# A change to a kernel

A Trainium2 kernel in raw Bass. Each change is traced through the code before it is run; then its result is given, and at the end why.

## The inputs

From the reference program:

~~~python
D_MODEL = 1024
BATCH = 1
SEQ = 512
DEPTH = 2
N_CONV_LAYERS = DEPTH // 2
N_ATTN_LAYERS = DEPTH - N_CONV_LAYERS
CONV_WIDTH = 31
HEAD_DIM = 64
N_Q_HEADS = D_MODEL // HEAD_DIM
N_KV_HEADS = 4
GQA_GROUP = N_Q_HEADS // N_KV_HEADS
WINDOW = 128
ROPE_THETA = 10000.0
N_EXPERTS = 16
N_GROUPS = 4
EXPERTS_PER_GROUP = N_EXPERTS // N_GROUPS
TOP_K = 2
D_EXPERT = D_MODEL // 2
EXPERT_BLOCK = 256
LN_EPS = 1e-5
NEG_INF = -1e30
DEEPNORM_ALPHA = (2.0 * DEPTH) ** 0.25
DEEPNORM_BETA = (8.0 * DEPTH) ** -0.25
kernel_name = "yoco_conformer_swa_sink_grouped_moe"
_drawn_inputs = setup_inputs
def setup_inputs(seed: int = 0) -> dict:
    key = jax.random.key(seed)
    ks = iter(jax.random.split(key, 32))
    f32 = jnp.float32
    def nrm(shape, scale):
        return jax.random.normal(next(ks), shape, f32) * scale
    D, E, F = D_MODEL, N_EXPERTS, D_EXPERT
    nA, nB = N_CONV_LAYERS, N_ATTN_LAYERS
    kvd = N_KV_HEADS * HEAD_DIM
    inp = {}
    inp['x'] = jax.random.normal(next(ks), (BATCH, SEQ, D), f32)
    inp['positions'] = jnp.broadcast_to(jnp.arange(SEQ, dtype=jnp.int32), (BATCH, SEQ))
    inp['conv_w1'] = nrm((nA, D, 2 * D), D ** -0.5)
    inp['conv_b1'] = nrm((nA, 2 * D), 0.02)
    inp['conv_dw'] = nrm((nA, CONV_WIDTH, D), CONV_WIDTH ** -0.5)
    inp['conv_dwb'] = nrm((nA, D), 0.02)
    inp['conv_ln_g'] = 1.0 + nrm((nA, D), 0.02)
    inp['conv_ln_b'] = nrm((nA, D), 0.02)
    inp['conv_w2'] = nrm((nA, D, D), D ** -0.5 * DEEPNORM_BETA)
    inp['conv_b2'] = nrm((nA, D), 0.02)
    inp['kv_w'] = jnp.concatenate([nrm((D, kvd), D ** -0.5),
                                   nrm((D, kvd), D ** -0.5 * DEEPNORM_BETA)], axis=1)
    inp['kv_b'] = nrm((2 * kvd,), 0.02)
    inp['attn_wq'] = nrm((nB, D, N_Q_HEADS * HEAD_DIM), D ** -0.5)
    inp['attn_bq'] = nrm((nB, N_Q_HEADS * HEAD_DIM), 0.02)
    inp['attn_sinks'] = nrm((nB, N_Q_HEADS), 1.0)
    inp['attn_wo'] = nrm((nB, N_Q_HEADS * HEAD_DIM, D), D ** -0.5 * DEEPNORM_BETA)
    inp['attn_bo'] = nrm((nB, D), 0.02)
    inp['router_w'] = nrm((D, E), D ** -0.5)
    inp['router_b'] = nrm((E,), 0.01)
    inp['moe_w_gate'] = nrm((DEPTH, E, D, F), D ** -0.5)
    inp['moe_w_up'] = nrm((DEPTH, E, D, F), D ** -0.5)
    inp['moe_w_down'] = nrm((DEPTH, E, F, D), F ** -0.5 * DEEPNORM_BETA)
    inp['ln_g'] = 1.0 + nrm((DEPTH, 2, D), 0.02)
    inp['ln_b'] = nrm((DEPTH, 2, D), 0.02)
    return inp
def setup_inputs(seed=0):
    import zlib
    import numpy as np
    out = dict(_drawn_inputs(seed))
    spreads = {}
    factors = {'conv_b1': 3.088,
     'conv_ln_g': 2.805,
     'conv_ln_b': 4.327,
     'kv_b': 3.937,
     'attn_bq': 44.364,
     'attn_sinks': 8.0}
    for name, (base, spread) in spreads.items():
        noise = np.random.default_rng([zlib.crc32(name.encode()), seed]).standard_normal(out[name].shape)
        drawn = base * np.exp(spread * noise) if base else spread * noise
        out[name] = __import__('jax').numpy.asarray(drawn.astype(out[name].dtype))
    for name, factor in factors.items():
        out[name] = (out[name] * factor).astype(out[name].dtype)
    return out
~~~

## The kernel

This version passes the check below. Parts that the changes do not touch are left out, as marked.

~~~python
import math
from contextlib import ExitStack
import concourse.bass as bass
from concourse import mybir
F32 = mybir.dt.float32
BF16 = mybir.dt.bfloat16
I32 = mybir.dt.int32
U32 = mybir.dt.uint32
ALU = mybir.AluOpType
ACT = mybir.ActivationFunctionType
AX = mybir.AxisListType
P = 128
D = 1024
S = 512
T = S // P
KD = D // P
CW = 31
HD = 64
HH = HD // 2
NQ = D // HD
NKV = 4
GQ = NQ // NKV
KVD = NKV * HD
E = 16
# ... lines 25 to 28 left out
CAP = 64
# ... lines 30 to 46 left out
def two_pi_parts():
    parts, rest = [], TWO_PI
    for bits in (6, 15, 24):
        part = math.floor(rest * 2.0 ** bits) / 2.0 ** bits
        parts.append(part)
        rest -= part
    return parts + [rest]
MAGIC = 1.5 * 2 ** 23
def trunk(nc, x_in, positions, conv_w1, conv_b1, conv_dw, conv_dwb, conv_ln_g, conv_ln_b,
# ... lines 56 to 63 left out
    with ExitStack() as ctx:
# ... lines 65 to 155 left out
        kr = view(2048, NKV, 2, HD)
        tq = [view(2560 + i * 256, 256) for i in range(2)]
        kT = view(3072, NKV, S)
# ... lines 159 to 162 left out
        oT = [view(11264 + i * D, KD, P) for i in range(2)]
# ... lines 164 to 174 left out
        yg = [[[slots[pair[t // 2]][:, (2 * (t % 2) + j) * D:(2 * (t % 2) + j + 1) * D] for j in range(2)]
               for t in range(T)] for pair in yg_slots]
# ... lines 177 to 193 left out
        ps = ctx.enter_context(nc.psum_tensor("ps", [P, 8, 512], F32))
# ... lines 195 to 277 left out
        s_firstx = sem("s_firstx")
        s_xp = sem("s_xp")
        s_diag = sem("s_diag")
        s_sum = sem("s_sum")
        s_rope = sem("s_rope")
        s_sin = sem("s_sin")
        s_ropeT = sem("s_ropeT")
        s_wkv = sem("s_wkv")
        s_wq = [sem(f"s_wq{i}") for i in range(2)]
        s_wo = [sem(f"s_wo{i}") for i in range(2)]
        bank_full = [sem(f"bank_full{i}") for i in range(3)]
        bank_read = [sem(f"bank_read{i}") for i in range(3)]
        s_kr = sem("s_kr")
        s_qr = sem("s_qr")
        s_S = sem("s_S")
        s_ss = sem("s_ss")
        s_negm = sem("s_negm")
        s_ex = sem("s_ex")
        s_pn = sem("s_pn")
        s_PTt = sem("s_PTt")
        s_PT = sem("s_PT")
        s_O = sem("s_O")
        s_oT = sem("s_oT")
        s_xb = sem("s_xb")
        s_out = sem("s_out")
        block = ctx.enter_context(nc.Block())
        w1_src = conv_w1[0].rearrange("(p k) (h n) -> p k h n", k=KD, h=2)
        w2_src = conv_w2[0].rearrange("(j p) n -> p j n", p=P)
        kv_src = kv_w.rearrange("(p k) n -> p k n", k=KD)
        wq_src = attn_wq[0].rearrange("(p k) n -> p k n", k=KD)
        wo_src = attn_wo[0].rearrange("(k p) n -> p k n", p=P)
        gate_src = moe_w_gate.rearrange("l e (p k) f -> p (l e) (k f)", k=KD)
        up_src = moe_w_up.rearrange("l e (p k) f -> p (l e) (k f)", k=KD)
# ... lines 311 to 325 stand in the diff
                pe.wait_ge(bank_read[bank - 5], n - 1)
        def full(eng, u):
            bank, n = place[u]
            eng.wait_ge(bank_full[bank - 5], n)
            return bank
        def taken(eng, u):
            bank, n = place[u]
            eng.wait_ge(bank_read[bank - 5], n)
        DWG = SHIFTS * (KD - DVE_TILES)
        wdw = wring[:, 0, 0:ROUNDS * DWG * GRP].rearrange("p (r g n) -> p r g n", r=ROUNDS, g=DWG)
        FIT = KD * F // REPW
        def shifted(c, q):
            slot_of, at = divmod(SHIFTS * (c - DVE_TILES) + q, FIT)
            return wring[:, 1 + slot_of, at * REPW:(at + 1) * REPW]
        def replicate(eng, c, shifts):
            eng.wait_ge(s_glu, c + 1)
            for s in shifts:
                for q in range(SHIFTS):
                    eng.dma_start(shifted(c, q)[s * GRP:(s + 1) * GRP, :],
                                  hpad[q * GRP:(q + 1) * GRP, c, s:s + REPW]).then_inc(s_rep[c - DVE_TILES], 16)
        def slot(i, *dims):
            v = wring[:, i, :]
            if len(dims) == 1:
                return v.rearrange("p (k n) -> p k n", k=dims[0])
            return v.rearrange("p (k h n) -> p k h n", k=dims[0], h=dims[1])
        def in_register(eng, reg, value):
            if isinstance(value, int):
                return value
            eng.reg_mov(reg, value)
            return eng.snap(reg, min_val=0, max_val=1 << 16)
        @block.sync
        def _(sp):
            def conv_in(c, n):
                at = P * (c % 2)
                for h in range(2):
                    sp.dma_start(slot(c // 2, KD, 2)[:, :, h, at:at + P * n],
# ... lines 362 to 367 left out
            for i in range(2):
                sp.dma_start(slot(4 + i, 4), w2_src[:, 4 * i:4 * i + 4, :]).then_inc(s_w2[i], 16)
            def weights(l, m):
                e, kind = divmod(m, 3)
                r = ring_order[l][m % RING]
                if kind == 2:
                    sp.dma_start(slots[r].rearrange("p (h n) -> p h n", h=2), down_src[:, E * l + e, :, :]
                                 ).then_inc(s_ring[r], 16)
                else:
                    sp.dma_start(slots[r], (gate_src, up_src)[kind][:, E * l + e, :]).then_inc(s_ring[r], 16)
            def consumed(l, m):
                e, kind = divmod(m, 3)
                sp.wait_ge(s_dn if kind == 2 else s_gud, E * l + e + 1)
# ... lines 381 to 398 left out
            sp.dma_start(slot(0, KD), kv_src).then_inc(s_wkv, 16)
            consumed(0, 3 * E - 7)
            sp.dma_start(slot(1, KD), wq_src[:, :, 0:512]).then_inc(s_wq[0], 16)
            consumed(0, 3 * E - 6)
            sp.dma_start(slot(2, KD), wq_src[:, :, 512:1024]).then_inc(s_wq[1], 16)
            sp.wait_ge(s_yg[T - 1], 32)
            consumed(0, 3 * E - 5)
            sp.dma_start(slot(3, KD), wo_src[:, :, 0:512]).then_inc(s_wo[0], 16)
            consumed(0, 3 * E - 2)
            sp.dma_start(slot(4, KD), wo_src[:, :, 512:1024]).then_inc(s_wo[1], 16)
            consumed(0, 3 * E - 1)
            weights(1, 0)
            full(sp, ("KV", T - 1))
            weights(1, 1)
            full(sp, ("Q0", T - 1))
            weights(1, 2)
            full(sp, ("Q1", T - 1))
            weights(1, 3)
            full(sp, ("W0", T - 1))
            weights(1, 4)
            full(sp, ("W1", T - 1))
# ... lines 420 to 429 left out
        def _(pe):
# ... lines 431 to 457 left out
            for c in range(KD):
# ... lines 459 to 463 left out
                w = slot(c // 2, KD, 2)
# ... lines 465 to 505 left out
            def stage_c(t):
# ... lines 507 to 512 left out
                for h in range(2):
                    for c in range(KD):
# ... lines 515 to 521 left out
                        last = pe.matmul(ps[:, 4 + h, :], hc[t % 2][:, c, :],
                                         slot(4 + c // 4, 4)[:, c % 4, h * 512:(h + 1) * 512],
# ... lines 524 to 647 left out
            def sums():
# ... lines 649 to 652 left out
                for t in range(T):
# ... lines 654 to 663 left out
                    def kept(first):
                        for i in range(2):
                            pe.wait_ge(s_yc, DEPTH * E - 1 + i)
                            for h in range(2):
                                part = slice(h * CAP, (h + 1) * CAP)
                                last = pe.matmul(halves[h], picksT[part, i, t * P:(t + 1) * P], ysb[i][part, :],
# ... lines 670 to 678 left out
            def experts(l):
                M0 = E * l
                def loaded(e, kind):
                    m = 3 * e + kind
                    r = ring_order[l][m % RING]
                    pe.wait_ge(s_ring[r], 16 * (3 * E // RING * l + m // RING + 1))
                    return slots[r].rearrange("p (k n) -> p k n", k=4 if kind == 2 else KD)
# ... lines 686 to 709 left out
                        pe.wait_ge(s_yc, e + M0)
                    down_products(4, hT[b], w, s_dn)
                def extras(e):
                    n = pe.value_load(extra[0:1, l, bass.ds(e, 1)], min_val=0, max_val=XBLK)
                    with pe.If(n > 0):
                        with pe.Fori(0, n):
                            now = pe.snap(g, min_val=1, max_val=4096)
                            pe.wait_ge(s_oxgT, now + 1)
                            quarter_products(5, (loaded(e, 0), loaded(e, 1)), s_ogate)
                            pe.wait_ge(s_oh, now)
                            pe.transpose(ps[:, 3, P:2 * P], ident[:, :], ident[:, :])
                            for c in range(2):
                                tr = pe.transpose(ps[:, 3, 2 * c * XROWS:2 * (c + 1) * XROWS], hhx[:, c::2],
                                                  ident[upper_half, upper_half])
                            tr.then_inc(s_oht, 1)
                            pe.wait_ge(s_ohTc, now)
                            w = loaded(e, 2)
                            pe.wait_ge(s_oyc, now)
                            quarter_down(7, w, s_od)
                            pe.reg_add(g, g, 1)
                for e in range(E):
                    if l == 1 and 8 <= e < 10:
                        turn_picks(e - 8)
                    stage_g(e, e % 2)
                    if e:
                        stage_h(e - 1, 1 - e % 2)
                    stage_u(e, e % 2)
                    if e:
                        stage_y(e - 1, 1 - e % 2)
                    else:
                        pe.wait_ge(s_xgT, M0 + 2)
                        pe.wait_ge(s_extra, l + 1)
                    extras(e)
# ... lines 743 to 750 stand in the diff
                    taken(pe, ("W0", t))
                    taken(pe, ("W1", t))
                elif kind in ("Xa", "Da"):
                    pe.wait_ge(s_ln, (T if kind == "Xa" else 2 * T) + t + 1)
                if kind in ("Xa", "Xb", "Da", "Db"):
                    j0 = 0 if kind[1] == "a" else 4
                    for j in range(4):
                        last = pe.transpose(ps[:, bank, j * P:(j + 1) * P], x_sb[:, t, j0 + j::KD], ident[:, :])
                elif kind in ("KV", "Q0", "Q1"):
                    taken(pe, ("Xa", t))
                    taken(pe, ("Xb", t))
                    w = {"KV": s_wkv, "Q0": s_wq[0], "Q1": s_wq[1]}[kind]
                    pe.wait_ge(w, 16)
                    at = {"KV": 0, "Q0": 1, "Q1": 2}[kind]
                    for k in range(KD):
                        last = pe.matmul(ps[:, bank, :], xTt[:, k, :], slot(at, KD)[:, k, :],
                                         start=(k == 0), stop=(k == KD - 1))
                elif kind == "KT":
                    pe.wait_ge(s_kr, t + 1)
                    for j in range(NKV):
                        last = pe.transpose(ps[:, bank, j * P:(j + 1) * P],
                                            kr[:, j, :, :].rearrange("p a b -> p (a b)"), ident[:, :])
                elif kind in ("QTa", "QTb"):
                    h = "ab".index(kind[2])
                    pe.wait_ge(s_qr, 2 * t + h + 1)
                    for j in range(4):
                        i = 8 * h + 2 * j
                        last = pe.transpose(ps[:, bank, j * P:(j + 1) * P],
                                            qr[:, i:i + 2, :].rearrange("p a b -> p (a b)"), ident[:, :])
                elif kind in ("W0", "W1"):
                    h = int(kind[1])
# ... lines 782 to 789 stand in the diff
                    last = rank_products(1, t, bank)
                else:
                    taken(pe, ("Da", t))
                    taken(pe, ("Db", t))
                    if t == T - 1:
                        pe.wait_ge(s_rwg, 2)
                    for k in range(KD):
                        last = pe.matmul(ps[:, bank, 0:E], xTt[:, k, :], (rwg if t == T - 1 else rw)[:, k, :],
                                         start=(k == 0), stop=(k == KD - 1))
                last.then_inc(bank_full[bank - 5], 1)
            def scores(t, kh):
                n = NKV * t + kh
                lo = 0 if t else P
                if kh == 0:
                    taken(pe, ("KT", t))
                    taken(pe, ("QTa", t))
                if kh == 2:
                    taken(pe, ("QTb", t))
                if n >= 1:
                    pe.wait_ge(s_ss, n)
                for j in range(2):
                    for r in range(2):
                        part = slice(r * HD, (r + 1) * HD)
                        last = pe.matmul(ps[:, r, j * 256 + lo:j * 256 + 256], qT[t % 2][part, 2 * kh + j, :],
                                         kT[part, kh, (t - 1) * P + lo:(t + 1) * P], start=True, stop=True)
                last.then_inc(s_S, 1)
            def turn(t, kh):
                n = NKV * t + kh
                pe.wait_ge(s_pn, n + 1)
                if n >= 1:
                    pe.wait_ge(s_PT, n)
                for i in range(GQ):
                    for s in range(0 if t else 1, 2):
                        last = pe.transpose(ps[:, 2 + i // 2, ((2 * i + s) % 4) * P:((2 * i + s) % 4 + 1) * P],
                                            pr[n % 2][:, i, s * P:(s + 1) * P], ident[:, :])
                last.then_inc(s_PTt, 1)
            def values(t, kh):
                n = NKV * t + kh
                pe.wait_ge(s_PT, n + 1)
                if n >= 1:
                    pe.wait_ge(s_oT, n)
                s0 = 0 if t else 1
                pt = PT.rearrange("p (r j s) n -> p r j s n", r=2, s=2)
                for s in range(s0, 2):
                    for r in range(2):
# ... lines 835 to 841 stand in the diff
                unit(u)
            for t in range(T):
                scores(t, 0)
                for kh, (early, late) in enumerate(fillers(t)):
                    for u in early:
                        unit(u)
                    if kh:
                        values(t, kh - 1)
                    for u in late:
                        unit(u)
# ... lines 852 to 860 stand in the diff
                if u[0] in "ER" and u[1] == T - 1:
                    idle(1, 8 if u[0] == "E" else 4)
            first_products(1, 24, T * KD)
            experts(1)
            sums()
        @block.vector
        def _(dve):
            done = [0]
            g = ctx.enter_context(dve.register("dve_extra"))
            r_dve = ctx.enter_context(dve.register("dve_r"))
            dve.reg_mov(g, 1)
            def own(ins):
                done[0] += 1
                ins.then_inc(s_dc, 1)
                dve.wait_ge(s_dc, done[0])
            dve.memset(dw_a.rearrange("p s c -> p (s c)"), 0.0).then_inc(s_dwzero, 1)
            for t in range(T):
                dve.wait_ge(s_x0T, t + 1)
                for h in range(2):
                    ins = dve.tensor_copy(xT[:, 4 * h:4 * h + 4, t * P:(t + 1) * P],
                                          ps[:, 2 * (t % 2) + h, :].rearrange("p (j n) -> p j n", j=4))
                ins.then_inc(s_xTd, 1)
            dve.wait_ge(s_b2, 16)
            own(dve.tensor_scalar(resrow, resrow, 1.0 / ALPHA, None, ALU.mult))
            for t in range(T):
                ins = dve.tensor_tensor(x_sb[:, t, :], x_sb[:, t, :], resrow, ALU.add)
            own(ins)
            dve.wait_ge(s_prT, 1)
            dve.tensor_copy(prmT[:, :], ps[:, 5, 0:NPRM])
            dve.tensor_copy(posT[:, :], ps[:, 5, 64:64 + T])
            dve.tensor_copy(wrep, ps[:, 5, P:P + ROUNDS * SHIFTS * (KD - DVE_TILES)])
            dve.wait_ge(s_pool0, 2)
            dve.tensor_reduce(fold, ident[:, :].rearrange("p (s j) -> p j s", s=SHIFTS), AX.X, ALU.add)
# ... lines 894 to 953 left out
            def norm_x(t, n, l, which, turned=None, pieces=1):
# ... lines 955 to 961 left out
                for i in range(pieces):
                    part = slice(i * D // pieces, (i + 1) * D // pieces)
                    dve.scalar_tensor_tensor(out=xt[:, part], in0=xt[:, part], scalar=rstd[:, n:n + 1],
                                             in1=lnrow[:, which, 1, part], op0=ALU.mult, op1=ALU.add).then_inc(s_ln, 1)
# ... lines 966 to 999 left out
            def places(l, t, bank):
                if l == 0:
                    dve.wait_ge(s_rank, t + 1)
                if t == T - 1:
                    dve.tensor_copy(cntf[:, 0, :], ps[:, bank, E:2 * E])
                taken_from = s_rankc if l == 0 else bank_read[bank - 5]
                dve.tensor_tensor(r2[:, :, :], onehot[:, :, t, :], ps[:, bank, 0:E].unsqueeze(1).to_broadcast([P, 2, E]),
                                  ALU.mult).then_inc(taken_from, 1)
                if l == 0:
                    dve.wait_ge(s_rankc, t + 1)
                else:
                    taken(dve, ("R", t))
                dve.tensor_reduce(place_f[:, :, t], r2[:, :, :], AX.X, ALU.add)
                with nc.allow_low_precision(reason="places are whole numbers below 2 ** 13"):
                    dve.tensor_reduce(place_i[:, :, t], r2[:, :, :], AX.X, ALU.add).then_inc(s_place, 1)
            def first_picks(l, t):
                if l == 0 and t == 0:
                    dve.wait_ge(s_xinit, 32)
                dve.wait_ge(s_place, T * l + t + 1)
                own(dve.tensor_scalar(firsts[:, t, :], first_rows[:, :], place_f[:, 0, t:t + 1], None, ALU.is_equal))
                dve.scalar_tensor_tensor(out=firsts[:, t, :], in0=first_rows[:, :], scalar=place_f[:, 1, t:t + 1],
                                         in1=firsts[:, t, :], op0=ALU.is_equal, op1=ALU.add).then_inc(s_first, 1)
# ... lines 1022 to 1040 left out
            for t in range(T):
                if t >= 2:
                    places(0, t - 2, 7)
                    first_picks(0, t - 2)
# ... lines 1045 to 1048 left out
                if t == T - 1:
                    def turned():
                        places(0, T - 2, 7)
# ... lines 1052 to 1055 left out
                    first_picks(0, T - 2)
# ... lines 1057 to 1065 left out
            places(0, T - 1, 7)
            first_picks(0, T - 1)
            table(0)
            def experts(l):
                M0 = E * l
                W0 = 7 * l
# ... lines 1072 to 1074 left out
                def copy_t(e, eh, b, later):
                    arrived = in_register(dve, r_dve, 16 * QUADS * (eh + W0))
# ... lines 1077 to 1123 left out
            def pick(part):
                if part == 0:
                    dve.wait_ge(s_kept, 1)
                elif part < 3:
                    for t in range(2 * part - 2, 2 * part):
# ... lines 1129 to 1132 left out
                elif part == 3:
                    own(dve.tensor_reduce(hit, hits, AX.X, ALU.add))
                    own(dve.tensor_tensor(gate_far, gate_w[:, :, :], hit, ALU.subtract))
                elif part == 4:
# ... lines 1137 to 1151 left out
                                                 op0=ALU.mult, op1=ALU.add))
                    norm_x(t, n + t, 1, 1, pieces=2 if t == T - 1 else 1)
            def combine(l, n):
                dve.wait_ge(s_xal, T * (l + 1))
                for t in range(T):
                    y0, y1 = yg[l][t]
                    dve.wait_ge(s_yg[t], 32 * (l + 1))
                    own(dve.scalar_tensor_tensor(out=x_sb[:, t, :], in0=y1, scalar=gate_w[:, 1, t:t + 1],
                                                 in1=x_sb[:, t, :], op0=ALU.mult, op1=ALU.add))
                    dve.wait_ge(s_y0g, T * l + t + 1)
                    dve.tensor_tensor(x_sb[:, t, :], x_sb[:, t, :], y0, ALU.add).then_inc(s_cmb, 1)
                    dve.wait_ge(s_cmb, T * l + t + 1)
                    norm_x(t, n + t, l, 1)
            experts(0)
            combine(0, n)
            n += T
            dve.wait_ge(s_ropeT, 1)
            dve.wait_ge(s_rows1, 16 * 2)
            def rotate(t, src, heads, dst, tmp):
                cs = cosb[:, t, :].unsqueeze(1).to_broadcast([P, heads, HH])
                sn = sinb[:, t, :].unsqueeze(1).to_broadcast([P, heads, HH])
                lo, hi = src[:, :, 0:HH], src[:, :, HH:HD]
                ta = tmp[0].rearrange("p (h d) -> p h d", h=heads)
                tb = tmp[1].rearrange("p (h d) -> p h d", h=heads)
                dve.tensor_tensor(ta, lo, cs, ALU.mult)
                own(dve.tensor_tensor(tb, hi, sn, ALU.mult))
                own(dve.tensor_tensor(dst[0], ta, tb, ALU.subtract))
                dve.tensor_tensor(ta, hi, cs, ALU.mult)
                own(dve.tensor_tensor(tb, lo, sn, ALU.mult))
                return dve.tensor_tensor(dst[1], ta, tb, ALU.add)
            def norm_tile(t, n):
                if t == 0:
                    dve.wait_ge(s_rows3, 16 * 3)
# ... lines 1185 to 1190 stand in the diff
            def take(u, n):
                kind, t = u
                if kind == "E":
# ... lines 1194 to 1202 stand in the diff
                    if t >= 1:
                        full(dve, ("KT", t - 1))
                    dve.tensor_tensor(v_sb[:, t, :], ps[:, bank, KVD:2 * KVD], kvrow[:, KVD:2 * KVD], ALU.add)
                    dve.tensor_tensor(k_sb, ps[:, bank, 0:KVD], kvrow[:, 0:KVD], ALU.add
                                      ).then_inc(bank_read[bank - 5], 1)
                    taken(dve, u)
                    own(rotate(t, k_sb.rearrange("p (h d) -> p h d", h=NKV), NKV,
                               (kr[:, :, 0, 0:HH], kr[:, :, 0, HH:HD]), tk))
                    dve.tensor_copy(kr[:, :, 1, :], kr[:, :, 0, :]).then_inc(s_kr, 1)
                elif kind in ("Q0", "Q1"):
                    h = int(kind[1])
                    if t >= 1:
                        full(dve, ("QT" + "ab"[h], t - 1))
                    dve.tensor_tensor(q_sb, ps[:, bank, :], bqrow[:, h * 512:(h + 1) * 512], ALU.add
                                      ).then_inc(bank_read[bank - 5], 1)
                    taken(dve, u)
                    part = qr[:, 8 * h:8 * h + 8, :]
                    rotate(t, q_sb.rearrange("p (h d) -> p h d", h=8), 8,
                           (part[:, :, 0:HH], part[:, :, HH:HD]), tq).then_inc(s_qr, 1)
                elif kind in ("W0", "W1"):
                    h = int(kind[1])
                    dve.wait_ge(s_xb, t + 1)
                    half_x = x_sb[:, t, h * 512:(h + 1) * 512]
                    dve.scalar_tensor_tensor(out=half_x, in0=half_x, scalar=ALPHA, in1=ps[:, bank, :],
                                             op0=ALU.mult, op1=ALU.add).then_inc(bank_read[bank - 5], 1)
                    if h == 1 and t == T - 1:
                        norm_tile(t, n)
                else:
                    places(1, t, bank)
                    first_picks(1, t)
            def soft(t, kh):
                m = NKV * t + kh
                lo = 0 if t else P
                dve.wait_ge(s_S, m + 1)
                if m >= 2:
                    dve.wait_ge(s_PTt, m - 1)
                sc = ps[:, 0:2, :].rearrange("p a (j s) -> p (a j) s", j=2)[:, :, lo:256]
                sv = pr[m % 2][:, :, lo:256]
                dve.scalar_tensor_tensor(out=sv, in0=sc, scalar=1.0 / math.sqrt(HD),
                                         in1=mask[:, lo:256].unsqueeze(1).to_broadcast([P, GQ, 256 - lo]),
                                         op0=ALU.mult, op1=ALU.add).then_inc(s_ss, 1)
                dve.wait_ge(s_ss, m + 1)
                gq = slice(kh * GQ, (kh + 1) * GQ)
                own(dve.tensor_reduce(mxs[:, gq], sv, AX.X, ALU.max))
                sk = sinkb[:, gq].rearrange("p (j r) -> p r j", r=2)
                mx = mxs[:, gq].rearrange("p (r j) -> p r j", r=2)
                own(dve.tensor_tensor(mx, mx, sk, ALU.max))
                dve.tensor_tensor(exs[:, 0, gq].rearrange("p (r j) -> p r j", r=2), sk, mx, ALU.subtract)
                dve.tensor_scalar(negm[:, gq], mxs[:, gq], -1.0, None, ALU.mult).then_inc(s_negm, 1)
            def normed_probs(t, kh):
                m = NKV * t + kh
                lo = 0 if t else P
                gq = slice(kh * GQ, (kh + 1) * GQ)
                dve.wait_ge(s_ex, m + 1)
                own(dve.tensor_tensor(den[:, gq], den[:, gq], exs[:, 1, gq], ALU.add))
                own(dve.reciprocal(rden[:, gq], den[:, gq]))
                sv = pr[m % 2][:, :, lo:256]
                dve.tensor_tensor(sv, sv, rden[:, gq].unsqueeze(2).to_broadcast([P, GQ, 256 - lo]), ALU.mult
                                  ).then_inc(s_pn, 1)
            for u in first_units:
                take(u, n)
# ... lines 1264 to 1269 stand in the diff
                    for u in early + late:
# ... lines 1271 to 1277 stand in the diff
            table(1)
            experts(1)
            dve.wait_ge(s_rows2, 16 * 2)
            combine_last(n)
        @block.scalar
        def _(act):
            g = ctx.enter_context(act.register("act_extra"))
            act.reg_mov(g, 1)
            nth = ctx.enter_context(act.register("act_nth"))
            act.sem_inc(s_oyc, 1)
            act.sem_inc(s_oy, 16 * QUADS)
            for t in range(T):
                act.dma_start(x_sb[:, t, :], x_rows[:, t, :]).then_inc(s_x[t], 16)
            act.dma_start(prm[PB1:PB1 + 16, :], conv_b1.rearrange("a (j p) -> (a j) p", p=P)).then_inc(s_small, 16)
            act.dma_start(prm[PDWB:PDWB + KD, :], conv_dwb.rearrange("a (j p) -> (a j) p", p=P)).then_inc(s_small, 16)
            act.dma_start(prm[PGAM:PGAM + KD, :], conv_ln_g.rearrange("a (j p) -> (a j) p", p=P)).then_inc(s_small, 16)
            act.dma_start(prm[PBET:PBET + KD, :], conv_ln_b.rearrange("a (j p) -> (a j) p", p=P)).then_inc(s_small, 16)
            taken_cols = slice(0, P * DVE_TILES)
            act.dma_start(dw_r[0:16, taken_cols], conv_dw[0, 0:16, taken_cols]).then_inc(s_small, 16)
            act.dma_start(dw_r[16:CW, taken_cols], conv_dw[0, 16:CW, taken_cols]).then_inc(s_small, 16)
            act.dma_start(pos_i[:, :], positions.rearrange("a (t p) -> (a t) p", p=P)).then_inc(s_small, 16)
            act.wait_ge(s_dwzero, 1)
            groups = SHIFTS * (KD - DVE_TILES)
            for r in range(ROUNDS):
                n = min(SHIFTS, CW - SHIFTS * r)
                act.dma_start(dw_a[groups * r:groups * (r + 1), 0:n, :],
                              conv_dw[0, SHIFTS * r:SHIFTS * r + n, P * DVE_TILES:].rearrange("s (g c) -> g s c", c=GRP)
                              ).then_inc(s_dwload, 16)
            act.dma_start(resrow, conv_b2[0].partition_broadcast(P)).then_inc(s_b2, 16)
            def norm_rows(l, w, signal):
                act.dma_start(lnrow[:, w, 0, :], ln_g[l, w].partition_broadcast(P)).then_inc(signal, 16)
                act.dma_start(lnrow[:, w, 1, :], ln_b[l, w].partition_broadcast(P)).then_inc(signal, 16)
            def later_loads():
# ... lines 1311 to 1315 left out
                for l in range(DEPTH):
                    for w, src in enumerate((ln_g, ln_b)):
# ... lines 1318 to 1365 left out
            def permuted(l, t):
                act.wait_ge(s_ln, 2 * T * l + t + 1)
                act.activation(x_perm[l][t], x_sb[:, t, :].rearrange("p (j k) -> p k j", k=KD), ACT.Copy).then_inc(s_xp, 1)
            silu_conv(0)
            for t in range(T):
# ... lines 1371 to 1374 left out
                if t == T - 2:
                    permuted(0, 0)
                    permuted(0, 1)
            permuted(0, T - 2)
            normed(T - 1)
            permuted(0, T - 1)
# ... lines 1381 to 1386 left out
            def experts(l):
# ... lines 1388 to 1425 left out
                for i in range(2):
                    for a, bank in enumerate(FIRST_BANKS[l]):
# ... lines 1428 to 1455 left out
            def take(u):
                kind, t = u
                into = {"Xa": xTt[:, 0:4, :], "Xb": xTt[:, 4:8, :], "Da": xTt[:, 0:4, :], "Db": xTt[:, 4:8, :],
                        "KT": kT[:, :, t * P:(t + 1) * P], "QTa": qT[t % 2][:, 0:4, :],
                        "QTb": qT[t % 2][:, 4:8, :]}.get(kind)
                if kind == "E" and t == T - 1:
                    act.wait_ge(s_zl, 2)
                    act.activation(aff[:, t, :], zlog[:, :], ACT.Sigmoid, scale=-1.0).then_inc(s_aff, 1)
                elif kind == "E":
                    bank = full(act, u)
                    act.activation(aff[:, t, :], ps[:, bank, 0:E], ACT.Sigmoid).then_inc(bank_read[bank - 5], 1)
                if into is not None:
                    bank = full(act, u)
                    act.activation(into, ps[:, bank, :].rearrange("p (j n) -> p j n", j=4), ACT.Copy
                                   ).then_inc(bank_read[bank - 5], 1)
            def exps(t, kh):
                m = NKV * t + kh
# ... lines 1473 to 1479 left out
                act.activation(exs[:, 1, gq], exs[:, 0, gq], ACT.Exp).then_inc(s_ex, 1)
            def keep_pt(t, kh):
                m = NKV * t + kh
                act.wait_ge(s_PTt, m + 1)
                if m >= 1:
                    act.wait_ge(s_O, m)
                s0 = 0 if t else 1
                pt = PT.rearrange("p (i s) n -> p i s n", s=2)[:, :, s0:2, :]
                src = ps[:, 2:4, :].rearrange("p a (i s n) -> p (a i) s n", i=2, s=2)[:, :, s0:2, :]
                act.activation(pt, src, ACT.Copy).then_inc(s_PT, 1)
            def keep_o(t, kh):
                m = NKV * t + kh
                act.wait_ge(s_O, m + 1)
                if t >= 2 and kh == 0:
                    full(act, ("W1", t - 2))
                act.activation(oT[t % 2][:, 2 * kh:2 * kh + 2, :], ps[:, 4, 0:256].rearrange("p (j n) -> p j n", j=2),
                               ACT.Copy).then_inc(s_oT, 1)
            for i, u in enumerate(first_units):
                take(u)
                if i == 1:
                    gated_y(0, T - 1)
            act.dma_start(resrow, attn_bo[0].partition_broadcast(P)).then_inc(s_rows3, 16)
            norm_rows(1, 0, s_rows3)
            for t in range(T):
                for kh, (early, late) in enumerate(fillers(t)):
                    if kh:
                        exps(t, kh)
                    for u in early:
                        take(u)
                    if kh == 0:
                        exps(t, 0)
                    if kh:
                        keep_o(t, kh - 1)
# ... lines 1513 to 1524 stand in the diff
                    permuted(1, T - 2)
            permuted(1, T - 1)
            experts(1)
            for t in range(T - 1):
                act.wait_ge(s_ln, 3 * T + t + 1)
                act.dma_start(out_rows[:, t, :], x_sb[:, t, :]).then_inc(s_out, 16)
            act.wait_ge(s_ln, 4 * T + 1)
            act.dma_start(out_rows[:, T - 1, D // 2:], x_sb[:, T - 1, D // 2:]).then_inc(s_out, 16)
            act.wait_ge(s_out, 16 * (T + 1))
        @block.gpsimd
        def _(pool):
            done = [0]
            g = ctx.enter_context(pool.register("pool_extra"))
            r_pool = ctx.enter_context(pool.register("pool_r"))
            pool.reg_mov(g, 1)
            nth = ctx.enter_context(pool.register("pool_nth"))
            pool.sem_inc(s_oxgT, 1)
            def own(ins):
                done[0] += 1
                ins.then_inc(s_pc, 1)
                pool.wait_ge(s_pc, done[0])
            own(pool.memset(ident[:, :], 0.0))
            pool.affine_select(out=ident[:, :], in_=ident[:, :], compare_op=ALU.not_equal, fill=1.0, base=0,
                               pattern=[[-1, P]], channel_multiplier=1).then_inc(s_pool0, 1)
            pool.memset(half[:, :], -0.5)
            pool.memset(zero[:, :], 0.0)
            pool.memset(hpad[:, :, CW - 1 + S:PADW], 0.0)
            pool.memset(hpad[:, :, 0:CW - 1], 0.0).then_inc(s_pool0, 1)
            pool.wait_ge(s_small, 16 * 7)
            pool.tensor_copy(pos_f[:, :], pos_i[:, :]).then_inc(s_rope, 1)
            own(pool.memset(ones[:, :], 1.0))
            pool.affine_select(out=upper[:, :], in_=ones[:, :], compare_op=ALU.is_gt, fill=0.0, base=0,
                               pattern=[[1, P]], channel_multiplier=-1)
            own(pool.memset(mask[:, :], 0.0))
            pool.affine_select(out=mask[:, 0:P], in_=mask[:, 0:P], compare_op=ALU.is_gt, fill=NEG, base=0,
# ... lines 1560 to 1584 left out
            for part in two_pi_parts():
                own(pool.tensor_scalar(tmp, turns, part, None, ALU.mult))
# ... lines 1587 to 1669 left out
            def residual(t):
                full(pool, ("Xa", t))
                full(pool, ("Xb", t))
# ... lines 1673 to 1692 left out
def kernel(**inputs):
# ... lines 1694 to 1699 left out
    for name in _INS:
        a = _np.ascontiguousarray(inputs[name])
        arrays[f"in_{name}_dram"] = a
        args.append(nc.dram_tensor(f"in_{name}_dram", a.shape, _mybir.dt.from_np(a.dtype), kind="ExternalInput").ap())
    for i, (shape, dtype) in enumerate(_OUTS):
        dt = _mybir.dt.from_np(_np.dtype(dtype))
        args.append(nc.dram_tensor(f"out_{i}_dram", shape, dt, kind="ExternalOutput").ap())
# ... lines 1707 to 1710 left out
~~~

## The check

Each version is built for the chip and then run in the instruction-level simulator with its race detector on. The run must end, and the outputs must be finite and agree with the reference within bounds. A version can fail by a data race, a semaphore race, a deadlock, NaN or inf, wrong values, a read of memory that it has not written, or a refusal by the build. The simulator fills memory that was never written with NaN and refuses most reads of bytes that still belong to an earlier tile.

## Change 1, to the kernel above

~~~diff
--- before.py
+++ after.py
@@ -311,15 +311,34 @@
         down_src = moe_w_down.rearrange("l e (h p j) n -> p (l e) h (j n)", h=2, p=P)
         D_BANK = (6, 6, 0, 2)
         def fillers(t):
+            if t == T - 1:
+                return [((("W0", t - 1),), (("R", t - 3),)), ((("W1", t - 1),), ()),
+                        ((("P0", t),), (("Da", t - 2), ("Db", t - 2))), ((("P1", t),), (("E", t - 2),))]
             plan = [("Xa Xb", "KV R"), ("Q0", "W0"), ("Q1", "KT"), ("QTa W1", "QTb Da Db E")]
             lag = {"X": 1, "K": 1, "Q": 1, "W": -1, "D": -2, "E": -2, "R": -3}
             units = [[[(u, t + lag[u[0]]) for u in part.split()] for part in pair] for pair in plan]
             return [tuple([(u, n) for u, n in part if 0 <= n < T] for part in pair) for pair in units]
         first_units = [(u, 0) for u in "Xa Xb KV Q0 Q1 KT QTa QTb".split()]
-        last_units = [("R", T - 3), ("W0", T - 1), ("Da", T - 2), ("Db", T - 2), ("E", T - 2), ("R", T - 2),
-                      ("W1", T - 1), ("Da", T - 1), ("Db", T - 1), ("E", T - 1), ("R", T - 1)]
-        order = first_units + [u for t in range(T) for pair in fillers(t) for part in pair for u in part] + last_units
-        place = {u: (5 + i % 3, i // 3 + 1) for i, u in enumerate(order)}
+        last_units = [("P2", T - 1), ("Da", T - 2), ("Db", T - 2), ("E", T - 2), ("R", T - 3), ("P3", T - 1), ("W0", T - 1),
+                      ("W1", T - 1), ("R", T - 2), ("Da", T - 1), ("Db", T - 1), ("E", T - 1), ("R", T - 1)]
+        def placed():
+            wanted = first_units + [u for t in range(T) for pair in fillers(t) for part in pair for u in part] + last_units
+            found, uses, held, bank = {}, {5: 0, 6: 0, 7: 0}, [], 7
+            for u in wanted:
+                if u == ("Da", T - 1):
+                    held = []
+                if u in found or u[0] in ("P1", "P2", "P3"):
+                    continue
+                for v in ((("W0", T - 1), ("W1", T - 1)) if u[0] == "P0" else (u,)):
+                    bank = 5 + (bank - 4) % 3
+                    while bank in held:
+                        bank = 5 + (bank - 4) % 3
+                    uses[bank] += 1
+                    found[v] = (bank, uses[bank])
+                if u[0] == "P0":
+                    held = [found["W0", T - 1][0], found["W1", T - 1][0]]
+            return found
+        place = placed()
         def free(pe, u):
             bank, n = place[u]
             if n > 1:
@@ -743,8 +762,24 @@
                 stage_h(E - 1, 1)
                 stage_y(E - 1, 1)
             experts(0)
+            def part(i):
+                t = T - 1
+                pe.wait_ge(s_oT, NKV * t + i + 1)
+                for h in range(2):
+                    u = (f"W{h}", t)
+                    if i == 0:
+                        free(pe, u)
+                        pe.wait_ge(s_wo[h], 16)
+                    for k in (2 * i, 2 * i + 1):
+                        last = pe.matmul(ps[:, place[u][0], :], oT[t % 2][:, k, :], slot(3 + h, KD)[:, k, :],
+                                         start=(k == 0), stop=(k == KD - 1))
+                    if i == NKV - 1:
+                        last.then_inc(bank_full[place[u][0] - 5], 1)
             def unit(u):
                 kind, t = u
+                if kind[0] == "P":
+                    part(int(kind[1]))
+                    return
                 free(pe, u)
                 bank = place[u][0]
                 if kind == "Da" and t == T - 1:
@@ -782,8 +817,6 @@
                     pe.wait_ge(s_oT, NKV * (t + 1))
                     pe.wait_ge(s_wo[h], 16)
                     for k in range(KD):
-                        if u == ("W1", T - 1) and k == KD - 2:
-                            unit(("R", T - 2))
                         last = pe.matmul(ps[:, bank, :], oT[t % 2][:, k, :], slot(3 + h, KD)[:, k, :],
                                          start=(k == 0), stop=(k == KD - 1))
                 elif kind == "R":
@@ -835,7 +868,7 @@
                         last = pe.matmul(ps[r * HD:(r + 1) * HD, 4, 0:256], v_sb[:, t - 1 + s, kh * HD:(kh + 1) * HD],
                                          pt[:, r, :, s, :], start=(s == s0), stop=(s == 1))
                 last.then_inc(s_O, 1)
-            first_after = {("W1", T - 1): (0, 3), ("Db", T - 1): (3, 7), ("E", T - 1): (7, 20), ("R", T - 1): (20, 24)}
+            first_after = {("R", T - 2): (0, 3), ("Db", T - 1): (3, 7), ("E", T - 1): (7, 20), ("R", T - 1): (20, 24)}
             pe.wait_ge(s_yg[0], 32)
             idle(0, 32)
             for u in first_units:
@@ -852,9 +885,12 @@
                     if kh + 1 < NKV:
                         scores(t, kh + 1)
                     turn(t, kh)
+                if t == T - 1:
+                    for u in last_units[0:3]:
+                        unit(u)
                 values(t, NKV - 1)
-            for u in last_units:
-                if u != ("R", T - 2):
+            for u in last_units[3:]:
+                if u[0] not in ("W0", "W1"):
                     unit(u)
                 if u in first_after:
                     first_products(1, *first_after[u])
@@ -1185,6 +1221,7 @@
                 taken(dve, ("W0", t))
                 taken(dve, ("W1", t))
                 def turned():
+                    places(1, T - 2, full(dve, ("R", T - 2)))
                     full(dve, ("Da", t))
                     full(dve, ("Db", t))
                 norm_x(t, n + t, 1, 0, turned if t == T - 1 else None)
@@ -1194,9 +1231,10 @@
                     if t == T - 1:
                         bank = full(dve, u)
                         unscaled_logits(1, n + t, ps[:, bank, 0:E], bank_read[bank - 5])
+                        first_picks(1, T - 2)
                     route(1, t)
                     return
-                if kind[0] in "XD" or kind in ("KT", "QTa", "QTb"):
+                if kind[0] in "XDP" or kind in ("KT", "QTa", "QTb") or u == ("R", T - 2):
                     return
                 bank = full(dve, u)
                 if kind == "KV":
@@ -1264,6 +1302,8 @@
             for t in range(T):
                 soft(t, 0)
                 for kh, (early, late) in enumerate(fillers(t)):
+                    if kh == NKV - 1 and t == T - 1:
+                        norm_tile(t - 1, n)
                     normed_probs(t, kh)
                     if kh == 0 and t >= 2:
                         norm_tile(t - 2, n)
@@ -1271,7 +1311,6 @@
                         take(u, n)
                     if kh + 1 < NKV:
                         soft(t, kh + 1)
-            norm_tile(T - 2, n)
             for u in last_units:
                 take(u, n)
             n += T
@@ -1513,12 +1552,12 @@
                     for u in late:
                         take(u)
                     keep_pt(t, kh)
+                    if t == T - 1 and kh < 2:
+                        permuted(1, kh)
                 keep_o(t, NKV - 1)
                 if t == 0:
                     act.wait_ge(s_ln, 2 * T)
                     norm_rows(1, 1, s_rows2)
-            permuted(1, 0)
-            permuted(1, 1)
             for u in last_units:
                 take(u)
                 if u == ("E", T - 2):
~~~

### Trace

Step 1. Hunks in order.
- `fillers`: a special plan for t=3. `last_units` is rewritten with P2 and P3. `placed()` replaces the i%3 rule for banks 5, 6, 7 and the counts of `bank_full`/`bank_read`.
- PE `part(i)`: W0/W1 of tile 3 in four pieces, touching oT[1], slots 3 and 4, `s_oT`, `s_wo`. `unit` dispatches P kinds.
- PE W branch: the nested R2 call goes.
- PE `first_after`: key W1,3 becomes R,2.
- PE end of t=3: `last_units[0:3]` run before `values(t, NKV - 1)`; the rest run after it, skipping W0/W1.
- DVE `turned`: `places(1, 2)` is added.
- DVE `take`: `first_picks(1, 2)` in E3; P kinds and R2 return.
- DVE loop: `norm_tile(2)` moves into kh=3.
- ACT: `permuted(1, 0)` and `permuted(1, 1)` move into t=3, kh=0 and 1.

Step 2. Placement by hand. With T=4, `bank` starts at 7, and `5 + (bank - 4) % 3` maps 7→5, 5→6, 6→7.
- first_units: Xa0 5(1), Xb0 6(1), KV0 7(1), Q0 5(2), Q1 6(2), KT0 7(2), QTa0 5(3), QTb0 6(3).
- t=0 has eight units, Xa1 7(3) to QTb1 5(6).
- t=1 has ten, Xa2 6(6) to QTb2 6(9).
- t=2 has thirteen, Xa3 7(9) through Da0 5(13), Db0 6(13), E0 7(13).
- t=3: W0,2 5(14); R0 6(14); W1,2 7(14). P0 places W0,3 at 5(15) and W1,3 at 6(15), then `held` = [5, 6].
- From there only bank 7 is open: Da1 7(15), Db1 7(16), E1 7(17), Da2 7(18), Db2 7(19), E2 7(20), R1 7(21), R2 7(22).
- At Da3 `held` empties: Da3 5(16), Db3 6(16), E3 7(23), R3 5(17).

The names P0..P3 never enter `place`, and `unit` returns before `free` for them. DVE returns by `kind[0] in "XDP"`; ACT finds `into` None. No missing key.

Step 3. Do the pieces accumulate correctly? P0 frees both banks: `bank_read[5] >= 14` (W0,2, read by DVE in kh=0) and `bank_read[6] >= 14` (R0, read by `places(1, 0)` in kh=0). k runs 0,1 / 2,3 / 4,5 / 6,7, with `start` only at k=0. Nothing else is placed in banks 5 and 6 until Da3, whose `free` asks for 15. `part(3)` increments `bank_full` once per bank, so SP's `full(sp, ("W0", T - 1))` is met only after all eight products. `wait_ge(s_oT, NKV * t + i + 1)` gives 13, 14, 15, 16, matching `keep_o(3, i)`, which writes chunks 2i and 2i+1. This part holds.

Step 4. First pair, t=3 kh=2: PE issues P0 (needs `keep_o(3, 0)`, done by ACT in kh=1), `values(3, 1)`, Da1, then Db1 after `bank_read[7] >= 15`. ACT in kh=2 runs `exps(3, 2)`, take P0, `keep_o(3, 1)` (s_O 14, from the `values(3, 1)` already issued), then takes Da1. The count reaches 15 and Db1 proceeds. `exps(3, 2)` depends on scores(3, 2), issued in kh=1. Closed.

Step 5. kh=3: PE issues P1 (s_oT 14), `values(3, 2)`, E1 (bank_read[7] 16, plus both D copies taken), then `turn(3, 3)`. DVE runs `norm_tile(2)` first; its `taken` waits on W0,2 and W1,2 are for reads DVE did in kh=0 and kh=1, so s_ln can reach 11 and `normed_probs(3, 3)` follows. ACT runs `exps(3, 3)`, `keep_o(3, 2)`, take E1 (count becomes 17), then `keep_pt(3, 3)`. No cycle in the loop.

Step 6. Second pair: who reads Da2 out of bank 7 before PE writes Db2? PE after the kh loop:

`if t == T - 1: for u in last_units[0:3]: unit(u)` and then `values(t, NKV - 1)`.

Those three are P2, Da2, Db2. P2 waits for s_oT 15, available. Da2 waits for bank_read[7] >= 17 (E1) and s_ln >= 11, both available; it raises bank_full[7] to 18. Db2 is 7(19), so `free` executes `pe.wait_ge(bank_read[bank - 5], n - 1)` with n - 1 = 18.

The eighteenth read is ACT's copy of Da2: `act.activation(into, ps[:, bank, :]...).then_inc(bank_read[bank - 5], 1)`. In ACT's program ("Da", 2) appears in no filler, since t=3 carries `("Da", t - 2)` = Da1. It occurs only in `for u in last_units: take(u)`, after `keep_o(t, NKV - 1)`.

Step 7. Can ACT reach that take? `keep_o(3, 3)` has m = 15 and executes `act.wait_ge(s_O, 16)`. s_O gets one increment per `values`, and the sixteenth is that of `values(3, 3)`, which PE issues only after Db2. So PE stands at Db2 waiting for bank_read[7] = 18, while ACT stands at `keep_o(3, 3)` waiting for s_O = 16. ACT's queue is strict FIFO, and the Trainium skill's TensorE page lets only LDWEIGHTS be pulled ahead while matmuls keep program order, so neither side can pass its wait.

Step 8. Could another increment supply 18? DVE's takes for Da and Db return at once. Its remaining bank-7 reads are R1 (use 21) and R2 (use 22). DVE passes E1's route, then E2's `route(1, 2)` comes before R1; R1's `full` needs bank_full[7] = 21, and E2 and R1 are behind PE's wait. Pool's printed lines only wait on Xa and Xb. Nothing printed adds the missing read. In the old order D2 was issued after `values(3, 3)`, and Da and Db took adjacent, different banks, so this wait did not exist. The cycle depends on no timing.

Step 9. Remaining places. `turned` waits on R2, which PE issues ahead of Da3 and which needs `route(1, 2)` and R1's read, both earlier on DVE: no added cycle. `first_picks(1, 2)` in E3 follows `places(1, 2)`; PE's products after E3 may wait for it, and DVE needs only E3 itself. `permuted(1, 0)` and `permuted(1, 1)` wait for s_ln 9 and 10, both supplied by DVE's t=2 and t=3, kh=0 norms. Where `x_perm[1]` lies is in omitted lines, so whether its earlier write meets a live attention buffer stays unsettled.

Step 10. The possible `x_perm` overlap rests on unseen lines and ranks below the cycle of steps 6 and 7, which is met on every schedule. Forecast: the run stops near the end of attention tile 3, with PE at `free` for Db2, ACT at `keep_o(3, 3)`, and DVE and SP waiting behind them.

Verdict before the run: it deadlocks (chance of passing: 3 in 100).

### Result

The version deadlocked.

~~~text
DeadlockException: Deadlock detected!
simulate(): machine quiescent with 38 timeline(s) still parked — deadlock:
  core 0 I-10567: parked on SemWait { wait: SyncWait { sync_type: semaphore, id: 235, ant_name: Some("s_O"), wait_mode: sem_ge_imm, wait_value: Some(16), wait_reg: None }, receive_overhead_ns: 8 }
  core 0 I-12817: parked on SemWait { wait: SyncWait { sync_type: semaphore, id: 141, ant_name: Some("s_mv"), wait_mode: sem_ge_imm, wait_value: Some(16), wait_reg: None }, receive_overhead_ns: 35 }
[cut]
~~~

## Trying a fix

Steps 6 and 7 found this fault: `s_O` at 16 is the wait of `keep_o(3, 3)`, while PE wants `bank_read[7]` at 18 for Db2. `s_mv` at 16 is likely a follower behind left-out lines. The message is cut. ACT must copy Da2 and Db2 before that `keep_o`, exactly once.

~~~diff
--- before.py
+++ after.py
@@ -1555,9 +1555,12 @@
                     if t == T - 1 and kh < 2:
                         permuted(1, kh)
+                if t == T - 1:
+                    for u in last_units[0:3]:
+                        take(u)
                 keep_o(t, NKV - 1)
                 if t == 0:
                     act.wait_ge(s_ln, 2 * T)
                     norm_rows(1, 1, s_rows2)
-            for u in last_units:
+            for u in last_units[3:]:
                 take(u)
                 if u == ("E", T - 2):
~~~

PE's P2 needs `s_oT` 15, which `keep_o(3, 2)` has given. ACT then copies Da2 and Db2, `bank_read[7]` reaches 18 and 19, and `values(3, 3)` brings `s_O` to 16. The slice `[3:]` keeps either copy from being counted twice. E1 has finished reading `xTt` before Da2 is signalled. The remaining risk is the earlier `permuted` writes, whose place is not printed, and other left-out waits. Chance of passing: 83 in 100.

The patched version passed the check.

The run confirms that the circle is gone and that no further fault stops the check; the patched version was not run on a chip. It cures the fault and keeps all three units ahead of `values`. "ACT must copy Da2 and Db2 before that `keep_o`" is too strong: Db2 waits for Da2's copy alone, so Db2's copy could follow. Shortening PE's slice to `last_units[0:2]`, with its second loop then starting at `last_units[2:]`, is another place to mend. The first try's `s_mv` reading guessed at left-out lines.

## Why change 1 failed

The rule comes from the code: a wait cannot be met by an increment that stands behind it in a circle of in-order engines. Before the change PE had nothing of tile 2's D units to wait for ahead of `values(3, 3)`, since both stood after it. A chip would hang too: the waits are real, ACT is strict FIFO and matmuls keep program order.

The trace in hindsight. Steps 6 and 7 decided it. The recount gives Da2 use 18, Db2 use 19, and `s_ln` thresholds 9, 10 and 11, as written. Step 8 is false at "Its remaining bank-7 reads are R1 (use 21) and R2 (use 22)": DVE also reads E3, use 23, through `unscaled_logits`; that too lies behind PE's wait, so the finding stands. Step 9's doubt about `x_perm[1]` rested on left-out lines. The patched version keeps the early `permuted(1, kh)` calls, so its pass settles that doubt for the simulator only.

To carry over. When work is moved ahead of another instruction on one engine, find for each of its waits the increment that meets it, here the read that frees a bank now reused back to back, and check that no wait at or before that increment on its engine needs the overtaken instruction, directly or through another engine.
